# A change to a kernel

A Trainium2 kernel in Tile. Each change is traced through the code before it is run; then its result is given, and at the end why.

## The reference

~~~python
import math
import jax, jax.numpy as jnp
from jax import lax
import numpy as np
D_MODEL = 1024
BATCH = 1
SEQ = 512
DEPTH = 1
N_MEM = 256
D_FF = 2816
D_CONV = D_MODEL
CONV_WIDTH = 31
D_SGU = D_MODEL
SGU_GROUPS = 4
CHUNK = 128
X_HEADS = 4
X_HEAD_DIM = D_MODEL // X_HEADS
D_IN = 2 * D_CONV + 2 * D_SGU + 2 * D_MODEL
EPS_RMS = 1e-6
EPS_LN = 1e-5
kernel_name = "hybrid_conformer_gmlp_memxattn_block"
def rms_norm(x, g):
    xf = x.astype(jnp.float32)
    y = xf * lax.rsqrt(jnp.mean(xf * xf, axis=-1, keepdims=True) + EPS_RMS)
    return (y * g.astype(jnp.float32)).astype(x.dtype)
def layer_norm(x, g, b):
    xf = x.astype(jnp.float32)
    mu = jnp.mean(xf, axis=-1, keepdims=True)
    xc = xf - mu
    var = jnp.mean(xc * xc, axis=-1, keepdims=True)
    y = xc * lax.rsqrt(var + EPS_LN)
    return (y * g.astype(jnp.float32) + b.astype(jnp.float32)).astype(x.dtype)
def swiglu(x, w_gu, w_down):
    gu = x @ w_gu
    g, u = jnp.split(gu, 2, axis=-1)
    return (jax.nn.silu(g) * u) @ w_down
def causal_depthwise_conv(a, w, b):
    c = a.shape[-1]
    y = lax.conv_general_dilated(
        a, w.astype(a.dtype)[:, None, :],
        window_strides=(1,), padding=[(CONV_WIDTH - 1, 0)],
        dimension_numbers=("NWC", "WIO", "NWC"),
        feature_group_count=c)
    return y + b.astype(a.dtype)
def conformer_conv_branch(a_val, a_gate, conv_w, conv_b, ln_g, ln_b, w_a_out):
    a = a_val * jax.nn.sigmoid(a_gate)
    a = causal_depthwise_conv(a, conv_w, conv_b)
    a = jax.nn.silu(layer_norm(a, ln_g, ln_b))
    return a @ w_a_out
def spatial_gating_branch(u, v, ln_g, ln_b, sgu_w, sgu_b, w_b_out):
    bsz, s, _ = u.shape
    u = jax.nn.gelu(u)
    v = layer_norm(jax.nn.gelu(v), ln_g, ln_b)
    n_chunks = s // CHUNK
    gd = D_SGU // SGU_GROUPS
    vc = v.reshape(bsz, n_chunks, CHUNK, SGU_GROUPS, gd)
    mask = jnp.tril(jnp.ones((CHUNK, CHUNK), dtype=bool))
    w_s = jnp.where(mask[None], sgu_w, 0.0).astype(v.dtype)
    mixed = jnp.einsum("gts,bcsgd->bctgd", w_s, vc)
    mixed = mixed + jnp.transpose(sgu_b)[None, None, :, :, None].astype(v.dtype)
    out = u * mixed.reshape(bsz, s, D_SGU)
    return out @ w_b_out
def memory_cross_attention(xn, memn, w_q, w_kv, w_o):
    bsz, s, _ = xn.shape
    q = (xn @ w_q).reshape(bsz, s, X_HEADS, X_HEAD_DIM)
    kv = memn @ w_kv
    k, v = jnp.split(kv, 2, axis=-1)
    k = k.reshape(bsz, N_MEM, X_HEADS, X_HEAD_DIM)
    v = v.reshape(bsz, N_MEM, X_HEADS, X_HEAD_DIM)
    scores = jnp.einsum("bshd,bmhd->bhsm", q.astype(jnp.float32), k.astype(jnp.float32))
    p = jax.nn.softmax(scores * (1.0 / math.sqrt(X_HEAD_DIM)), axis=-1).astype(v.dtype)
    o = jnp.einsum("bhsm,bmhd->bshd", p, v).reshape(bsz, s, D_MODEL)
    return o @ w_o
def setup_inputs(seed: int = 0) -> dict:
    key = jax.random.key(seed)
    ks = jax.random.split(key, 32)
    def dense(k, shape, fan_in):
        return jax.random.normal(k, shape, jnp.float32) * (fan_in ** -0.5)
    def gain(k, shape):
        return 1.0 + 0.02 * jax.random.normal(k, shape, jnp.float32)
    def small(k, shape):
        return 0.02 * jax.random.normal(k, shape, jnp.float32)
    L = DEPTH
    return {
        "x": jax.random.normal(ks[0], (BATCH, SEQ, D_MODEL), jnp.float32),
        "mem": jax.random.normal(ks[1], (BATCH, N_MEM, D_MODEL), jnp.float32),
        "ffn1_norm": gain(ks[2], (L, D_MODEL)),
        "ffn1_w_gu": dense(ks[3], (L, D_MODEL, 2 * D_FF), D_MODEL),
        "ffn1_w_down": dense(ks[4], (L, D_FF, D_MODEL), D_FF),
        "mix_norm": gain(ks[5], (L, D_MODEL)),
        "w_in": dense(ks[6], (L, D_MODEL, D_IN), D_MODEL),
        "b_in": small(ks[7], (L, D_IN)),
        "conv_w": dense(ks[8], (L, CONV_WIDTH, D_CONV), CONV_WIDTH),
        "conv_b": small(ks[9], (L, D_CONV)),
        "conv_ln_g": gain(ks[10], (L, D_CONV)),
        "conv_ln_b": small(ks[11], (L, D_CONV)),
        "w_a_out": dense(ks[12], (L, D_CONV, D_MODEL), D_CONV),
        "sgu_ln_g": gain(ks[13], (L, D_SGU)),
        "sgu_ln_b": small(ks[14], (L, D_SGU)),
        "sgu_w": dense(ks[15], (L, SGU_GROUPS, CHUNK, CHUNK), CHUNK),
        "sgu_b": gain(ks[16], (L, SGU_GROUPS, CHUNK)),
        "w_b_out": dense(ks[17], (L, D_SGU, D_MODEL), D_SGU),
        "w_out": dense(ks[18], (L, D_MODEL, D_MODEL), D_MODEL),
        "xattn_norm": gain(ks[19], (L, D_MODEL)),
        "mem_norm": gain(ks[20], (L, D_MODEL)),
        "w_q": dense(ks[21], (L, D_MODEL, D_MODEL), D_MODEL),
        "w_kv": dense(ks[22], (L, D_MODEL, 2 * D_MODEL), D_MODEL),
        "w_o": dense(ks[23], (L, D_MODEL, D_MODEL), D_MODEL),
        "ffn2_norm": gain(ks[24], (L, D_MODEL)),
        "ffn2_w_gu": dense(ks[25], (L, D_MODEL, 2 * D_FF), D_MODEL),
        "ffn2_w_down": dense(ks[26], (L, D_FF, D_MODEL), D_FF),
        "final_norm": gain(ks[27], (D_MODEL,)),
    }
def reference(x, mem, ffn1_norm, ffn1_w_gu, ffn1_w_down, mix_norm, w_in, b_in,
              conv_w, conv_b, conv_ln_g, conv_ln_b, w_a_out,
              sgu_ln_g, sgu_ln_b, sgu_w, sgu_b, w_b_out, w_out,
              xattn_norm, mem_norm, w_q, w_kv, w_o,
              ffn2_norm, ffn2_w_gu, ffn2_w_down, final_norm):
    split_at = [D_CONV, 2 * D_CONV, 2 * D_CONV + D_SGU, 2 * D_CONV + 2 * D_SGU,
                2 * D_CONV + 2 * D_SGU + D_MODEL]
    h = x
    for l in range(DEPTH):
        h = h + 0.5 * swiglu(rms_norm(h, ffn1_norm[l]), ffn1_w_gu[l], ffn1_w_down[l])
        n = rms_norm(h, mix_norm[l])
        p = n @ w_in[l] + b_in[l]
        a_val, a_gate, b_u, b_v, g_a, g_b = jnp.split(p, split_at, axis=-1)
        y_a = conformer_conv_branch(a_val, a_gate, conv_w[l], conv_b[l],
                                    conv_ln_g[l], conv_ln_b[l], w_a_out[l])
        y_b = spatial_gating_branch(b_u, b_v, sgu_ln_g[l], sgu_ln_b[l],
                                    sgu_w[l], sgu_b[l], w_b_out[l])
        merged = jax.nn.sigmoid(g_a) * y_a + jax.nn.sigmoid(g_b) * y_b
        h = h + merged @ w_out[l]
        h = h + memory_cross_attention(rms_norm(h, xattn_norm[l]), rms_norm(mem, mem_norm[l]),
                                       w_q[l], w_kv[l], w_o[l])
        h = h + 0.5 * swiglu(rms_norm(h, ffn2_norm[l]), ffn2_w_gu[l], ffn2_w_down[l])
    return rms_norm(h, final_norm)
_drawn_inputs = setup_inputs
def setup_inputs(seed=0):
    import zlib
    import numpy as np
    out = dict(_drawn_inputs(seed))
    spreads = {}
    factors = {'ffn1_norm': 6.219,
     'mix_norm': 4.545,
     'b_in': 4.824,
     'conv_b': 16.87,
     'conv_ln_g': 49.438,
     'conv_ln_b': 47.773,
     'sgu_ln_g': 21.979,
     'sgu_ln_b': 22.479,
     'sgu_b': 8.0,
     'xattn_norm': 8.0,
     'mem_norm': 8.0,
     'ffn2_norm': 24.282,
     'final_norm': 30.436}
    for name, (base, spread) in spreads.items():
        noise = np.random.default_rng([zlib.crc32(name.encode()), seed]).standard_normal(out[name].shape)
        drawn = base * np.exp(spread * noise) if base else spread * noise
        out[name] = __import__('jax').numpy.asarray(drawn.astype(out[name].dtype))
    for name, factor in factors.items():
        out[name] = (out[name] * factor).astype(out[name].dtype)
    return out
~~~

## The kernel

This version passes the check below.

~~~python
import math
from collections import deque
from contextlib import ExitStack
import concourse.bass as bass
import concourse.tile as tile
from concourse import mybir
from concourse.masks import make_identity
from concourse._compat import with_exitstack
F32 = mybir.dt.float32
F32R = mybir.dt.float32r
AF = mybir.ActivationFunctionType
ALU = mybir.AluOpType
PSUM = bass.MemoryType.PSUM
P = 128
D = 1024
T = 512
NM = 256
DT = D // P
TT = T // P
MT = NM // P
DFF = 2816
FT = DFF // P
CW = 31
GROUPS = 4
GD = D // GROUPS
HEADS = 4
HD = D // HEADS
EPS_RMS = 1e-6
EPS_LN = 1e-5
MM_US, SPLIT_US, OP_US = 0.65, 1.14, 0.66
VECS = [("ffn1_norm", 8), ("mix_norm", 8), ("xattn_norm", 8), ("mem_norm", 8), ("ffn2_norm", 8),
        ("final_norm", 8), ("conv_b", 8), ("conv_ln_g", 8), ("conv_ln_b", 8), ("b_in", 32),
        ("conv_w", 8 * CW), ("sgu_b", GROUPS)]
VOFF, _o = {}, 0
for _n, _w in VECS:
    VOFF[_n] = _o
    _o += _w
NV = _o
@with_exitstack
def conformer_layer(ctx: ExitStack, tc: tile.TileContext, xT, memT, vecs, rows, w_gu1, w_dn1, w_in_f, w_in_t,
                    w_a, w_b, sgu_wT, w_out, w_q, w_k, w_v, w_o, w_gu2, w_dn2, outT):
    nc = tc.nc
    V, S, G, PE = nc.vector, nc.scalar, nc.gpsimd, nc.tensor
    const = ctx.enter_context(tc.tile_pool(name="const", bufs=1))
    wpool = ctx.enter_context(tc.tile_pool(name="wpool", bufs=1))
    tmp = ctx.enter_context(tc.tile_pool(name="tmp", bufs=1))
    big = ctx.enter_context(tc.tile_pool(name="big", bufs=1))
    ps = ctx.enter_context(tc.tile_pool(name="ps", bufs=6, space=PSUM))
    ps2 = ctx.enter_context(tc.tile_pool(name="ps2", bufs=2, space=PSUM))
    vec = const.tile([P, NV], F32, name="vec")
    h = const.tile([P, DT, T], F32, name="h")
    xhi = const.tile([P, DT, T], F32R, name="xhi")
    xlo = const.tile([P, DT, T], F32R, name="xlo")
    xh = [xhi[:, k, :] for k in range(DT)]
    xl = [xlo[:, k, :] for k in range(DT)]
    ident = const.tile([P, P], F32, name="ident")
    ones = const.tile([P, P], F32, name="ones")
    avg = const.tile([P, P], F32, name="avg")
    mhalf = const.tile([P, TT], F32, name="mhalf")
    make_identity(nc, ident)
    G.memset(ones, 1.0)
    G.memset(avg, 1.0 / D)
    G.memset(mhalf, -0.5)
    def col(name, i):
        return vec[:, VOFF[name] + i:VOFF[name] + i + 1]
    def ev(name, n=T, dt=F32):
        return tmp.tile([P, n], dt, tag="ev", name=name, bufs=5)
    def wfetch(srcs, name):
        raw = wpool.tile([P, 1024], F32, tag="raw", name=name, bufs=4)
        n = 0
        for src in srcs:
            m = src.shape[1] * src.shape[2]
            nc.sync.dma_start(out=raw[:, n:n + m], in_=src.rearrange("p k c -> p (k c)"))
            n += m
        return raw[:, :n]
    def wsplit(raw, c, name):
        n = raw.shape[1]
        hi = wpool.tile([P, 1024], F32R, tag="whi", name=name + "h", bufs=3)[:, :n]
        lo = wpool.tile([P, 1024], F32R, tag="wlo", name=name + "l", bufs=3)[:, :n]
        S.copy(out=hi, in_=raw)
        V.tensor_tensor(out=lo, in0=raw, in1=hi.bitcast(F32), op=ALU.subtract)
        return hi.rearrange("p (k c) -> p k c", c=c), lo.rearrange("p (k c) -> p k c", c=c)
    def wload(src, name):
        return wsplit(wfetch([src], name), src.shape[2], name)
    def mm3(out, whi, wlo, ahi, alo, start, stop):
        PE.matmul(out, whi, ahi, start=start, stop=False)
        PE.matmul(out, whi, alo, start=False, stop=False)
        PE.matmul(out, wlo, ahi, start=False, stop=stop)
    steps = deque()
    room = [None]
    def spend(us):
        if room[0] is not None:
            room[0] = min(room[0], 4.0) - us
            while steps and room[0] > 0:
                used = next(steps[0], None)
                if used is None:
                    steps.popleft()
                else:
                    room[0] -= used
    def spend_all():
        while steps:
            for _ in steps.popleft():
                pass
        room[0] = None
    def new_ps(name):
        return ps.tile([P, T], F32, tag="mm", name=name)
    def part(acc, wsrc, ahi, alo, k0, k1, name):
        nk = wsrc.shape[1]
        whi, wlo = wload(wsrc[:, k0:k1, :], f"{name}w{k0}")
        for k in range(k0, k1):
            mm3(acc, whi[:, k - k0, :], wlo[:, k - k0, :], ahi[k], alo[k], k == 0, k == nk - 1)
        spend(SPLIT_US - MM_US * (k1 - k0) * acc.shape[1] / T)
    def linear(wsrc, ahi, alo, name, n=T):
        nk = wsrc.shape[1]
        acc = new_ps(name)[:, :n]
        for k0 in range(0, nk, 8):
            part(acc, wsrc, ahi, alo, k0, min(nk, k0 + 8), name)
        return acc
    def linear_pair(wsrcs, ahi, alo, name):
        accs = [new_ps(f"{name}{i}") for i in range(2)]
        for k0 in range(0, DT, DT // 2):
            ks = slice(k0, k0 + DT // 2)
            whi, wlo = wsplit(wfetch([w[:, ks, :] for w in wsrcs], f"{name}w{k0}"), P, f"{name}w{k0}")
            for k in range(k0, k0 + DT // 2):
                for i in range(2):
                    c = i * DT // 2 + k - k0
                    mm3(accs[i], whi[:, c, :], wlo[:, c, :], ahi[k], alo[k], k == 0, k == DT - 1)
        return accs
    def linear_rows(wsrc, ahi, alo, ntok, name):
        nk = wsrc.shape[1]
        accs = [new_ps(f"{name}{t}") for t in range(ntok)]
        for k0 in range(0, nk, 2):
            whi, wlo = wload(wsrc[:, k0:k0 + 2, :], f"{name}w{k0}")
            for k in (k0, k0 + 1):
                for t in range(ntok):
                    a_h, a_l = ahi[k][:, t * P:(t + 1) * P], alo[k][:, t * P:(t + 1) * P]
                    PE.matmul(accs[t], a_h, whi[:, k - k0, :], start=k == 0, stop=False)
                    PE.matmul(accs[t], a_h, wlo[:, k - k0, :], start=False, stop=False)
                    PE.matmul(accs[t], a_l, whi[:, k - k0, :], start=False, stop=k == nk - 1)
            spend(SPLIT_US - MM_US * 2 * ntok)
        return accs
    def split(hi, lo, src):
        S.copy(out=hi, in_=src)
        V.tensor_tensor(out=lo, in0=src, in1=hi.bitcast(F32), op=ALU.subtract)
    def split_scaled(hi, lo, src, g):
        S.activation(hi, src, AF.Copy, scale=g)
        V.scalar_tensor_tensor(out=lo, in0=src, scalar=g, in1=hi.bitcast(F32), op0=ALU.mult, op1=ALU.subtract)
    def add_square(acc, src, first):
        if first:
            S.activation(acc, src, AF.Square)
        else:
            sq = ev("sq", acc.shape[1])
            S.activation(sq, src, AF.Square)
            V.tensor_tensor(out=acc, in0=acc, in1=sq, op=ALU.add)
    def pow_mhalf(ms, n, name):
        r = tmp.tile([P, TT], F32, tag="rcol", name=name, bufs=3)[:, :n]
        G.tensor_tensor(out=r, in0=ms, in1=mhalf[:, :n], op=ALU.pow)
        return r
    def rstat(accs, n, eps, name, copy=True):
        nt = n // P
        pc = ps2.tile([P, T], F32, tag="st", name=name + "c")[:, :nt]
        for t in range(nt):
            for i, acc in enumerate(accs):
                PE.matmul(pc[:, t:t + 1], acc[:, t * P:(t + 1) * P], avg[:, 0:1], start=i == 0, stop=i == len(accs) - 1)
        ms = tmp.tile([P, TT], F32, tag="ms", name=name + "m", bufs=2)[:, :nt]
        V.tensor_scalar(out=ms, in0=pc, scalar1=eps, scalar2=None, op0=ALU.add)
        rc = pow_mhalf(ms, nt, name + "r")
        dg = ev(name + "d", n)
        for t in range(nt):
            V.tensor_scalar(out=dg[:, t * P:(t + 1) * P], in0=ident, scalar1=rc[:, t:t + 1], scalar2=None, op0=ALU.mult)
        pb = ps2.tile([P, T], F32, tag="st", name=name + "b")[:, :n]
        PE.matmul(pb, ones, dg, start=True, stop=True)
        if not copy:
            return rc, pb
        rb = tmp.tile([P, n], F32, tag=f"rb{n}", name=name + "rb", bufs=1)
        S.copy(out=rb, in_=pb)
        return rc, rb
    def split_x(m, g):
        split_scaled(xhi[:, m, :], xlo[:, m, :], h[:, m, :], col(g, m))
    def prep(m, g, acc):
        split_x(m, g)
        add_square(acc, h[:, m, :], m == 0)
    def new_acc(name):
        return tmp.tile([P, T], F32, tag="acc", name=name, bufs=1)
    def slot(name, dt=F32):
        return big.tile([P, T], dt, tag="s", name=name, bufs=50)
    def pair(name):
        return slot(name + "h", F32R), slot(name + "l", F32R)
    def gate_up(pg, pu, rb, j):
        g1 = ev("g1")
        V.tensor_tensor(out=g1, in0=pg, in1=rb, op=ALU.mult)
        s1 = ev("s1")
        S.activation(s1, g1, AF.Silu)
        u1 = ev("u1")
        V.tensor_tensor(out=u1, in0=pu, in1=rb, op=ALU.mult)
        f = ev("f")
        V.tensor_tensor(out=f, in0=s1, in1=u1, op=ALU.mult)
        hi, lo = pair(f"f{j}")
        split(hi, lo, f)
        return hi, lo
    def ffn_up(w_gu, rb, first=()):
        f = [gate_up(pg, pu, rb, j) for j, (pg, pu) in enumerate(first)]
        for j in range(len(first), FT):
            pg = linear(w_gu[j], xh, xl, f"g{j}")
            pu = linear(w_gu[FT + j], xh, xl, f"u{j}")
            f.append(gate_up(pg, pu, rb, j))
        return [a for a, _ in f], [b for _, b in f]
    def add_half(m, pd, ts=slice(0, T)):
        V.scalar_tensor_tensor(out=h[:, m, ts], in0=pd, scalar=0.5, in1=h[:, m, ts], op0=ALU.mult, op1=ALU.add)
    HF = DT // 2
    raws = []
    for k in range(DT):
        nc.sync.dma_start(out=h[:, k, :], in_=xT[:, k, :])
        if k == 0:
            nc.sync.dma_start(out=vec, in_=vecs)
        if k % 2 == 0:
            j, k0 = k // 2 % 2, k // HF * HF
            raws.append(wfetch([w_gu1[j][:, k0:k0 + HF, :], w_gu1[FT + j][:, k0:k0 + HF, :]], f"first{k}"))
    firsts = [(new_ps(f"fg{j}"), new_ps(f"fu{j}")) for j in range(2)]
    ws = []
    for k in range(DT):
        split_x(k, "ffn1_norm")
        if k % HF < 2:
            ws.append(wsplit(raws[len(ws)], P, f"first{k}"))
        if k % HF == 0:
            continue
        for kk in (k - 1, k) if k % HF == 1 else (k,):
            for j in range(2):
                whi, wlo = ws[kk // HF * 2 + j]
                for i in range(2):
                    c = i * HF + kk % HF
                    mm3(firsts[j][i], whi[:, c, :], wlo[:, c, :], xh[kk], xl[kk], kk == 0, kk == DT - 1)
    acc = new_acc("acc0")
    for k in range(DT):
        add_square(acc, h[:, k, :], k == 0)
    _, rb = rstat([acc], T, EPS_RMS, "n1")
    fh, fl = ffn_up(w_gu1, rb, firsts)
    mh, ml = [], []
    macc = tmp.tile([P, NM], F32, tag="macc", name="macc", bufs=1)
    def mem_operands(k0):
        raw = wfetch([memT[:, k0:k0 + HF, :]], f"mem{k0}")
        for k in range(HF):
            if k % 2 == 0:
                hi, lo = pair(f"m{k0 + k}")
            c = slice(k % 2 * NM, (k % 2 + 1) * NM)
            m = raw[:, k * NM:(k + 1) * NM]
            split_scaled(hi[:, c], lo[:, c], m, col("mem_norm", k0 + k))
            add_square(macc, m, k0 + k == 0)
            mh.append(hi[:, c])
            ml.append(lo[:, c])
    acc = new_acc("acc1")
    for m in range(DT):
        add_half(m, linear(w_dn1[m], fh, fl, f"d{m}"))
        add_square(acc, h[:, m, :], m == 0)
        if m in (2, 4):
            mem_operands((m - 2) // 2 * HF)
    mrc, mrb = rstat([macc], NM, EPS_RMS, "nm")
    kts = []
    def key(m):
        if m % 2 == 0:
            kts.append(slot(f"kt{m}"))
        pk = linear(w_k[m], mh, ml, f"pk{m}", n=NM)
        V.tensor_tensor(out=kts[-1][:, m % 2 * NM:(m % 2 + 1) * NM], in0=pk, in1=mrb, op=ALU.mult)
        spend(OP_US / 2)
    for m in range(6):
        key(m)
        if m == 1:
            _, rb = rstat([acc], T, EPS_RMS, "n2")
            for k in range(DT):
                t = ev("xn")
                V.scalar_tensor_tensor(out=t, in0=h[:, k, :], scalar=col("mix_norm", k), in1=rb, op0=ALU.mult,
                                       op1=ALU.mult)
                split(xh[k], xl[k], t)
    csum = slot("csum")
    aps, cv = [], []
    def conv(i0):
        cs = [slot(f"cv{i0 + n}") for n in range(2)]
        cv.extend(cs)
        for back in range(CW):
            for n in range(2):
                i = i0 + n
                o, w = cs[n][:, back:], col("conv_w", i * CW + CW - 1 - back)
                if back == 0:
                    S.activation(o, aps[i], AF.Identity, scale=w, bias=col("conv_b", i))
                else:
                    V.scalar_tensor_tensor(out=o, in0=aps[i][:, :T - back], scalar=w, in1=o, op0=ALU.mult, op1=ALU.add)
                    yield OP_US
        if i0 == 0:
            V.tensor_tensor(out=csum, in0=cs[0], in1=cs[1], op=ALU.add)
        else:
            for n in range(2):
                V.tensor_tensor(out=csum, in0=csum, in1=cs[n], op=ALU.add)
        yield OP_US
    room[0] = 0
    for i in range(DT):
        pv = linear(w_in_f[i], xh, xl, f"av{i}")
        pg = linear(w_in_f[DT + i], xh, xl, f"ag{i}")
        g1 = ev("ag1")
        S.activation(g1, pg, AF.Sigmoid, bias=col("b_in", 8 + i))
        ap = slot(f"ap{i}")
        V.scalar_tensor_tensor(out=ap, in0=pv, scalar=col("b_in", i), in1=g1, op0=ALU.add, op1=ALU.mult)
        aps.append(ap)
        spend(OP_US)
        if i % 2:
            steps.append(conv(i - 1))
    wsr = slot("wsr")
    nc.gpsimd.dma_start(out=wsr, in_=sgu_wT.rearrange("s g t -> s (g t)"))
    wsr3 = wsr.rearrange("s (g t) -> s g t", g=GROUPS)
    G.affine_select(out=wsr3, in_=wsr3, compare_op=ALU.is_ge, fill=0.0, base=0, pattern=[[0, GROUPS], [1, P]],
                    channel_multiplier=-1)
    wsh, wsl = pair("ws")
    split(wsh, wsl, wsr)
    def row(i, half, name):
        t = slot(name)
        nc.gpsimd.dma_start(out=t, in_=rows[i:i + 1, half * T:(half + 1) * T].partition_broadcast(P))
        return t
    def token_major(which):
        out = [[None, None] for _ in range(TT)]
        for half in range(2):
            br = row(which, half, f"br{which}{half}")
            accs = linear_rows(w_in_t[2 * which + half], xh, xl, TT, f"r{which}{half}")
            for t in range(TT):
                o = slot(f"uv{which}{half}{t}")
                V.tensor_tensor(out=o, in0=accs[t], in1=br, op=ALU.add)
                S.activation(o, o, AF.Gelu_apprx_tanh)
                out[t][half] = o
            spend(TT * OP_US)
        return out
    vb = token_major(1)
    gr = [row(2, i, f"gr{i}") for i in range(2)]
    bb = [row(3, i, f"bb{i}") for i in range(2)]
    def norm_v():
        for t in range(TT):
            st = tmp.tile([P, 2, 6], F32, tag="st6", name="st", bufs=2)
            for half in range(2):
                V.bn_stats(out=st[:, half, :], in_=vb[t][half])
                yield OP_US
            mv = tmp.tile([P, 2], F32, tag="mv", name="mv", bufs=2)
            V.bn_aggr(out=mv, in_=st)
            va = tmp.tile([P, 1], F32, tag="va", name="va", bufs=2)
            V.tensor_scalar(out=va, in0=mv[:, 1:2], scalar1=EPS_LN, scalar2=None, op0=ALU.add)
            rs = pow_mhalf(va, 1, "rs")
            for half in range(2):
                V.scalar_tensor_tensor(out=vb[t][half], in0=vb[t][half], scalar=mv[:, 0:1], in1=gr[half],
                                       op0=ALU.subtract, op1=ALU.mult)
                yield OP_US
            for half in range(2):
                V.scalar_tensor_tensor(out=vb[t][half], in0=vb[t][half], scalar=rs, in1=bb[half], op0=ALU.mult,
                                       op1=ALU.add)
                yield OP_US
    steps.appendleft(norm_v())
    ub = token_major(0)
    def split_v(half, t):
        vh, vl = pair("v")
        split(vh, vl, vb[t][half])
        spend(OP_US)
        return vh, vl
    def mix(half, t, vh, vl):
        pm = new_ps("pm")
        for g2 in range(2):
            gs = slice(g2 * GD, (g2 + 1) * GD)
            ws = slice((2 * half + g2) * P, (2 * half + g2 + 1) * P)
            mm3(pm[:, gs], wsh[:, ws], wsl[:, ws], vh[:, gs], vl[:, gs], True, True)
        for g2 in range(2):
            gs = slice(g2 * GD, (g2 + 1) * GD)
            V.scalar_tensor_tensor(out=ub[t][half][:, gs], in0=pm[:, gs], scalar=col("sgu_b", 2 * half + g2),
                                   in1=ub[t][half][:, gs], op0=ALU.add, op1=ALU.mult)
        spend(OP_US)
    obh, obl = [], []
    def transposed_u(k):
        pt = ps2.tile([P, T], F32, tag="st", name="pt")
        for t in range(TT):
            PE.transpose(pt[:, t * P:(t + 1) * P], ub[t][k // 4][:, (k % 4) * P:(k % 4 + 1) * P], ident)
        hi, lo = pair(f"ob{k}")
        split(hi, lo, pt)
        obh.append(hi)
        obl.append(lo)
        spend(OP_US)
    vts = [[None, None], [None, None]]
    def value(half):
        accs = linear_rows(w_v[half], mh, ml, MT, f"pv{half}")
        for t in range(MT):
            vts[t][half] = slot(f"vt{half}{t}")
            S.activation(vts[t][half], accs[t], AF.Copy, scale=mrc[:, t:t + 1])
    nv = split_v(0, 0)
    rest = [lambda m=m: key(m) for m in range(6, DT)] + [lambda: value(0), lambda: None, lambda: value(1)]
    for m in range(DT):
        if m < len(rest):
            rest[m]()
        v = nv
        if m + 1 < DT:
            nv = split_v((m + 1) // TT, (m + 1) % TT)
        mix(m // TT, m % TT, *v)
        if m >= TT:
            transposed_u(m - TT)
    for k in range(TT, DT):
        transposed_u(k)
    tb = []
    for m in range(DT):
        pg = linear(w_in_f[3 * DT + m], xh, xl, f"gb{m}")
        g1 = ev("gb1")
        S.activation(g1, pg, AF.Sigmoid, bias=col("b_in", 24 + m))
        py = linear(w_b[m], obh, obl, f"yb{m}")
        tb.append(slot(f"tb{m}"))
        V.tensor_tensor(out=tb[m], in0=py, in1=g1, op=ALU.mult)
        spend(OP_US)
    def gate_a(m):
        pg = linear(w_in_f[2 * DT + m], xh, xl, f"ga{m}")
        g1 = slot(f"sga{m}")
        S.activation(g1, pg, AF.Sigmoid, bias=col("b_in", 16 + m))
        return g1
    sga = [gate_a(m) for m in range(2)]
    spend_all()
    pmean = ps2.tile([P, T], F32, tag="st", name="pmean")
    PE.matmul(pmean, avg, csum, start=True, stop=True)
    mean = ev("mean")
    S.copy(out=mean, in_=pmean)
    csq = new_acc("csq")
    for i in range(DT):
        V.tensor_tensor(out=cv[i], in0=cv[i], in1=mean, op=ALU.subtract)
        add_square(csq, cv[i], i == 0)
    _, rln = rstat([csq], T, EPS_LN, "nc")
    sga += [gate_a(m) for m in range(2, DT)]
    aah, aal = [], []
    for i in range(DT):
        V.tensor_tensor(out=cv[i], in0=cv[i], in1=rln, op=ALU.mult)
        y = ev("lny")
        S.activation(y, cv[i], AF.Identity, scale=col("conv_ln_g", i), bias=col("conv_ln_b", i))
        sg = ev("lns")
        S.activation(sg, y, AF.Sigmoid)
        V.tensor_tensor(out=y, in0=y, in1=sg, op=ALU.mult)
        hi, lo = pair(f"aa{i}")
        split(hi, lo, y)
        aah.append(hi)
        aal.append(lo)
    mgh, mgl = [], []
    py01 = linear_pair([w_a[0], w_a[1]], aah, aal, "ya")
    for m in range(DT):
        py = py01[m] if m < 2 else linear(w_a[m], aah, aal, f"ya{m}")
        g1 = ev("ga1")
        V.tensor_tensor(out=g1, in0=py, in1=sga[m], op=ALU.mult)
        V.tensor_tensor(out=g1, in0=g1, in1=tb[m], op=ALU.add)
        hi, lo = pair(f"mg{m}")
        split(hi, lo, g1)
        mgh.append(hi)
        mgl.append(lo)
    for m in range(DT):
        po = linear(w_out[m], mgh, mgl, f"o{m}")
        if m == 0:
            acc = new_acc("acc2")
        V.tensor_tensor(out=h[:, m, :], in0=po, in1=h[:, m, :], op=ALU.add)
        prep(m, "xattn_norm", acc)
    rc, rb = rstat([acc], T, EPS_RMS, "n3")
    acc = new_acc("acc3")
    oh, ol = [], []
    scale = 1.0 / math.sqrt(HD)
    HT = HD // P
    kh, kl = [], []
    for i in range(DT // 2):
        hi, lo = pair(f"k{i}")
        split(hi, lo, kts[i])
        for c in (slice(0, NM), slice(NM, 2 * NM)):
            kh.append(hi[:, c])
            kl.append(lo[:, c])
    vh, vl = [[None, None], [None, None]], [[None, None], [None, None]]
    for half in range(2):
        for t in range(MT):
            vh[t][half], vl[t][half] = pair(f"vm{half}{t}")
            split(vh[t][half], vl[t][half], vts[t][half])
    def query(i):
        pq = linear(w_q[i], xh, xl, f"pq{i}")
        t = ev("qt")
        V.tensor_tensor(out=t, in0=pq, in1=rb, op=ALU.mult)
        hi, lo = pair(f"q{i}")
        split(hi, lo, t)
        return hi, lo
    def softmax(hd):
        out = []
        for t2 in range(0, TT, 2):
            sc = ps2.tile([P, 2, NM], F32, tag="st", name="sc")
            for u in range(2):
                ts = slice((t2 + u) * P, (t2 + u + 1) * P)
                for i in range(HT):
                    k = hd * HT + i
                    mm3(sc[:, u, :], q[k][0][:, ts], q[k][1][:, ts], kh[k], kl[k], i == 0, i == HT - 1)
            mx = tmp.tile([P, 4, 2], F32, tag="mx", name="mx", bufs=4)
            V.reduce_max(out=mx[:, 0, :], in_=sc, axis=mybir.AxisListType.X)
            V.tensor_scalar(out=mx[:, 1, :], in0=mx[:, 0, :], scalar1=-scale, scalar2=None, op0=ALU.mult)
            pr = slot("pr")
            for u in range(2):
                S.activation(pr[:, u * NM:(u + 1) * NM], sc[:, u, :], AF.Exp, scale=scale, bias=mx[:, 1, u:u + 1],
                             accum_out=mx[:, 2, u:u + 1])
            V.reciprocal(out=mx[:, 3, :], in_=mx[:, 2, :])
            for u in range(2):
                e = pr[:, u * NM:(u + 1) * NM]
                V.tensor_scalar(out=e, in0=e, scalar1=mx[:, 3, u:u + 1], scalar2=None, op0=ALU.mult)
                out.append(e)
        return out
    def transposed(pr):
        out = []
        for j in range(MT):
            pt = ps2.tile([P, T], F32, tag="st", name="ptt")
            for t in range(TT):
                PE.transpose(pt[:, t * P:(t + 1) * P], pr[t][:, j * P:(j + 1) * P], ident)
            hi, lo = pair("p")
            split(hi, lo, pt)
            out.append((hi, lo))
        return out
    def weighted(hd, p):
        for i in range(HT):
            k = hd * HT + i
            po = new_ps("po")
            kc = slice(k % 4 * P, (k % 4 + 1) * P)
            for j in range(MT):
                mm3(po, vh[j][k // 4][:, kc], vl[j][k // 4][:, kc], p[j][0], p[j][1], j == 0, j == MT - 1)
            hi, lo = pair(f"oo{k}")
            split(hi, lo, po)
            oh.append(hi)
            ol.append(lo)
    po = [None] * DT
    def attn_out(m, k0, k1):
        if k0 == 0:
            po[m] = new_ps(f"wo{m}")
        part(po[m], w_o[m], oh, ol, k0, k1, f"wo{m}")
        if k1 == DT:
            V.tensor_tensor(out=h[:, m, :], in0=po[m], in1=h[:, m, :], op=ALU.add)
            prep(m, "ffn2_norm", acc)
    q = {}
    def fill(i):
        if i < DT:
            q[i] = query(i)
        elif i == DT:
            attn_out(0, 0, 4)
        else:
            attn_out(i - DT, 0, 6)
    for i in range(3):
        fill(i)
    for hd in range(HEADS):
        pr = softmax(hd)
        fill(2 * hd + 3)
        p = transposed(pr)
        fill(2 * hd + 4)
        weighted(hd, p)
    attn_out(0, 4, 6)
    attn_out(3, 0, 6)
    attn_out(0, 6, 8)
    for m in range(1, 4):
        attn_out(m, 6, 8)
    for m in range(4, DT):
        attn_out(m, 0, 8)
    _, rb = rstat([acc], T, EPS_RMS, "n4")
    fh, fl = ffn_up(w_gu2, rb)
    acc = new_acc("acc4")
    last = DT - 1
    for m in range(last):
        add_half(m, linear(w_dn2[m], fh, fl, f"d{m}"))
        add_square(acc, h[:, m, :], m == 0)
        S.activation(h[:, m, :], h[:, m, :], AF.Copy, scale=col("final_norm", m))
    ws = [wload(w_dn2[last][:, k0:min(FT, k0 + 8), :], f"dl{k0}") for k0 in range(0, FT, 8)]
    for i in range(2):
        ts = slice(i * T // 2, (i + 1) * T // 2)
        pd = new_ps(f"dl{i}")[:, :T // 2]
        for k in range(FT):
            whi, wlo = ws[k // 8]
            mm3(pd, whi[:, k % 8, :], wlo[:, k % 8, :], fh[k][:, ts], fl[k][:, ts], k == 0, k == FT - 1)
        add_half(last, pd, ts)
        sq = ev("sq", T // 2)
        S.activation(sq, h[:, last, ts], AF.Square)
        _, pb = rstat([acc[:, ts], sq], T // 2, EPS_RMS, f"nf{i}", copy=False)
        S.activation(h[:, last, ts], h[:, last, ts], AF.Copy, scale=col("final_norm", last))
        for m0, m1 in ((0, 3), (3, 6), (6, DT)):
            V.tensor_tensor(out=h[:, m0:m1, ts], in0=h[:, m0:m1, ts],
                            in1=pb.unsqueeze(1).to_broadcast([P, m1 - m0, T // 2]), op=ALU.mult)
            nc.sync.dma_start(out=outT[:, m0:m1, ts], in_=h[:, m0:m1, ts])
def kernel(**inputs):
    import numpy as np
    import concourse.bacc as bacc
    from concourse.bass_utils import run_bass_kernel_spmd
    a = {k: np.asarray(v) for k, v in inputs.items()}
    def feat(v, n):
        return v.reshape(n, P).T
    def cols(w):
        k, n = w.shape
        return np.ascontiguousarray(w.reshape(k // P, P, n // P, P).transpose(2, 1, 0, 3))
    def wide(w):
        k, n = w.shape
        return np.ascontiguousarray(w.reshape(k // P, P, n // T, T).transpose(2, 1, 0, 3))
    def tokT(x):
        n = x.shape[0]
        return np.ascontiguousarray(x.reshape(n, DT, P).transpose(2, 1, 0))
    w_in, b_in = a["w_in"][0], a["b_in"][0]
    parts = {n: feat(a[n].reshape(-1), DT) for n in ("ffn1_norm", "mix_norm", "xattn_norm", "mem_norm", "ffn2_norm",
                                                     "final_norm", "conv_b", "conv_ln_g", "conv_ln_b")}
    parts["b_in"] = feat(np.concatenate([b_in[:2 * D], b_in[4 * D:]]), 32)
    parts["conv_w"] = a["conv_w"][0].reshape(CW, DT, P).transpose(2, 1, 0).reshape(P, DT * CW)
    parts["sgu_b"] = a["sgu_b"][0].T
    arrays = {
        "xT": tokT(a["x"][0]),
        "memT": tokT(a["mem"][0]),
        "vecs": np.ascontiguousarray(np.concatenate([parts[n] for n, _ in VECS], axis=1)),
        "rows": np.ascontiguousarray(np.stack([b_in[2 * D:3 * D], b_in[3 * D:4 * D], a["sgu_ln_g"][0], a["sgu_ln_b"][0]])),
        "w_gu1": cols(a["ffn1_w_gu"][0]),
        "w_dn1": cols(a["ffn1_w_down"][0]),
        "w_in_f": cols(np.concatenate([w_in[:, :2 * D], w_in[:, 4 * D:]], axis=1)),
        "w_in_t": wide(w_in[:, 2 * D:4 * D]),
        "w_a": cols(a["w_a_out"][0]),
        "w_b": cols(a["w_b_out"][0]),
        "sgu_wT": np.ascontiguousarray(a["sgu_w"][0].transpose(2, 0, 1)),
        "w_out": cols(a["w_out"][0]),
        "w_q": cols(a["w_q"][0]),
        "w_k": cols(a["w_kv"][0][:, :D]),
        "w_v": wide(a["w_kv"][0][:, D:]),
        "w_o": cols(a["w_o"][0]),
        "w_gu2": cols(a["ffn2_w_gu"][0]),
        "w_dn2": cols(a["ffn2_w_down"][0]),
    }
    nc = bacc.Bacc("TRN2", target_bir_lowering=False, num_devices=1)
    args = [nc.dram_tensor(n, v.shape, F32, kind="ExternalInput").ap() for n, v in arrays.items()]
    out = nc.dram_tensor("outT", [P, DT, T], F32, kind="ExternalOutput").ap()
    with tile.TileContext(nc, schedule_with_timeline_sim=True) as tc:
        conformer_layer(tc, *args, out)
    r = run_bass_kernel_spmd(nc, [arrays], core_ids=[0])
    y = np.asarray(r.results[0]["outT"])
    return np.ascontiguousarray(y.transpose(2, 1, 0).reshape(1, T, D))
~~~

## The check

Each version is built for the chip and then run in the instruction-level simulator with its race detector on. The run must end, and the outputs must be finite and agree with the reference within bounds. A version can fail by a data race, a semaphore race, a deadlock, NaN or inf, wrong values, a read of memory that it has not written, or a refusal by the build. The simulator fills memory that was never written with NaN and refuses most reads of bytes that still belong to an earlier tile. Tile gives a tile its slot at its first write; tiles of one tag take their slots in the order in which the code first writes them, while other ready work may be reordered; a deadlock over slots is found when the kernel is built.

## Change 1, to the kernel above

~~~diff
--- before.py
+++ after.py
@@ -86,22 +86,24 @@
         PE.matmul(out, whi, ahi, start=start, stop=False)
         PE.matmul(out, whi, alo, start=False, stop=False)
         PE.matmul(out, wlo, ahi, start=False, stop=stop)
-    steps = deque()
+    soon, later = deque(), deque()
     room = [None]
     def spend(us):
         if room[0] is not None:
             room[0] = min(room[0], 4.0) - us
-            while steps and room[0] > 0:
+            while (soon or later) and room[0] > 0:
+                steps = soon or later
                 used = next(steps[0], None)
                 if used is None:
                     steps.popleft()
-                else:
-                    room[0] -= used
-    def spend_all():
+                    continue
+                room[0] -= used
+                if steps is later and len(steps) > 1:
+                    steps[0], steps[1] = steps[1], steps[0]
+    def finish(steps):
         while steps:
             for _ in steps.popleft():
                 pass
-        room[0] = None
     def new_ps(name):
         return ps.tile([P, T], F32, tag="mm", name=name)
     def part(acc, wsrc, ahi, alo, k0, k1, name):
@@ -272,24 +274,20 @@
                                        op1=ALU.mult)
                 split(xh[k], xl[k], t)
     csum = slot("csum")
-    aps, cv = [], []
-    def conv(i0):
-        cs = [slot(f"cv{i0 + n}") for n in range(2)]
-        cv.extend(cs)
+    aps, cv, done = [], {}, []
+    def conv(i):
+        c = slot(f"cv{i}")
+        cv[i] = c
         for back in range(CW):
-            for n in range(2):
-                i = i0 + n
-                o, w = cs[n][:, back:], col("conv_w", i * CW + CW - 1 - back)
-                if back == 0:
-                    S.activation(o, aps[i], AF.Identity, scale=w, bias=col("conv_b", i))
-                else:
-                    V.scalar_tensor_tensor(out=o, in0=aps[i][:, :T - back], scalar=w, in1=o, op0=ALU.mult, op1=ALU.add)
-                    yield OP_US
-        if i0 == 0:
-            V.tensor_tensor(out=csum, in0=cs[0], in1=cs[1], op=ALU.add)
-        else:
-            for n in range(2):
-                V.tensor_tensor(out=csum, in0=csum, in1=cs[n], op=ALU.add)
+            o, w = c[:, back:], col("conv_w", i * CW + CW - 1 - back)
+            if back == 0:
+                S.activation(o, aps[i], AF.Identity, scale=w, bias=col("conv_b", i))
+            else:
+                V.scalar_tensor_tensor(out=o, in0=aps[i][:, :T - back], scalar=w, in1=o, op0=ALU.mult, op1=ALU.add)
+                yield OP_US
+        done.append(c)
+        if len(done) > 1:
+            V.tensor_tensor(out=csum, in0=done[0] if len(done) == 2 else csum, in1=c, op=ALU.add)
         yield OP_US
     room[0] = 0
     for i in range(DT):
@@ -301,8 +299,7 @@
         V.scalar_tensor_tensor(out=ap, in0=pv, scalar=col("b_in", i), in1=g1, op0=ALU.add, op1=ALU.mult)
         aps.append(ap)
         spend(OP_US)
-        if i % 2:
-            steps.append(conv(i - 1))
+        later.append(conv(i))
     wsr = slot("wsr")
     nc.gpsimd.dma_start(out=wsr, in_=sgu_wT.rearrange("s g t -> s (g t)"))
     wsr3 = wsr.rearrange("s (g t) -> s g t", g=GROUPS)
@@ -348,7 +345,7 @@
                 V.scalar_tensor_tensor(out=vb[t][half], in0=vb[t][half], scalar=rs, in1=bb[half], op0=ALU.mult,
                                        op1=ALU.add)
                 yield OP_US
-    steps.appendleft(norm_v())
+    soon.append(norm_v())
     ub = token_major(0)
     def split_v(half, t):
         vh, vl = pair("v")
@@ -382,8 +379,14 @@
         for t in range(MT):
             vts[t][half] = slot(f"vt{half}{t}")
             S.activation(vts[t][half], accs[t], AF.Copy, scale=mrc[:, t:t + 1])
+    finish(soon)
     nv = split_v(0, 0)
-    rest = [lambda m=m: key(m) for m in range(6, DT)] + [lambda: value(0), lambda: None, lambda: value(1)]
+    sgb = {}
+    def gate_b(m):
+        pg = linear(w_in_f[3 * DT + m], xh, xl, f"gb{m}")
+        sgb[m] = slot(f"sgb{m}")
+        S.activation(sgb[m], pg, AF.Sigmoid, bias=col("b_in", 24 + m))
+    rest = [lambda m=m: key(m) for m in range(6, DT)] + [lambda m=m: gate_b(m) for m in range(DT - 2)]
     for m in range(DT):
         if m < len(rest):
             rest[m]()
@@ -394,23 +397,20 @@
         if m >= TT:
             transposed_u(m - TT)
     for k in range(TT, DT):
+        if k % 2 == 0:
+            gate_b(TT + k // 2)
         transposed_u(k)
-    tb = []
     for m in range(DT):
-        pg = linear(w_in_f[3 * DT + m], xh, xl, f"gb{m}")
-        g1 = ev("gb1")
-        S.activation(g1, pg, AF.Sigmoid, bias=col("b_in", 24 + m))
         py = linear(w_b[m], obh, obl, f"yb{m}")
-        tb.append(slot(f"tb{m}"))
-        V.tensor_tensor(out=tb[m], in0=py, in1=g1, op=ALU.mult)
+        V.tensor_tensor(out=sgb[m], in0=py, in1=sgb[m], op=ALU.mult)
         spend(OP_US)
     def gate_a(m):
         pg = linear(w_in_f[2 * DT + m], xh, xl, f"ga{m}")
         g1 = slot(f"sga{m}")
         S.activation(g1, pg, AF.Sigmoid, bias=col("b_in", 16 + m))
         return g1
-    sga = [gate_a(m) for m in range(2)]
-    spend_all()
+    finish(later)
+    room[0] = None
     pmean = ps2.tile([P, T], F32, tag="st", name="pmean")
     PE.matmul(pmean, avg, csum, start=True, stop=True)
     mean = ev("mean")
@@ -420,7 +420,9 @@
         V.tensor_tensor(out=cv[i], in0=cv[i], in1=mean, op=ALU.subtract)
         add_square(csq, cv[i], i == 0)
     _, rln = rstat([csq], T, EPS_LN, "nc")
-    sga += [gate_a(m) for m in range(2, DT)]
+    sga = [gate_a(m) for m in range(DT)]
+    for half in range(2):
+        value(half)
     aah, aal = [], []
     for i in range(DT):
         V.tensor_tensor(out=cv[i], in0=cv[i], in1=rln, op=ALU.mult)
@@ -439,7 +441,7 @@
         py = py01[m] if m < 2 else linear(w_a[m], aah, aal, f"ya{m}")
         g1 = ev("ga1")
         V.tensor_tensor(out=g1, in0=py, in1=sga[m], op=ALU.mult)
-        V.tensor_tensor(out=g1, in0=g1, in1=tb[m], op=ALU.add)
+        V.tensor_tensor(out=g1, in0=g1, in1=sgb[m], op=ALU.add)
         hi, lo = pair(f"mg{m}")
         split(hi, lo, g1)
         mgh.append(hi)
~~~

### Trace

1. The diff by hunk.
 - Hunk 1: the deque `steps` becomes `soon` and `later`. `spend` prefers `soon` and swaps the first two entries of `later`. `spend_all` becomes `finish(steps)`.
 - Hunk 2: `conv` handles one channel block and `cv` becomes a dict. A list `done` drives the sum into `csum`. All are tiles of tag "s", 50 slots.
 - Hunk 3: `later.append(conv(i))` for every i.
 - Hunk 4: `norm_v` goes to `soon`.
 - Hunk 5: `finish(soon)` comes before `split_v(0, 0)`. `gate_b` is new and writes `sgb[m]` (tag "s") from an "mm" PSUM tile. `rest` drops `value`.
 - Hunk 6: `gate_b(TT + k // 2)` joins the tail of the transposes. The `w_b` loop multiplies into `sgb[m]` in place. `finish(later)` and `room[0] = None` follow.
 - Hunk 7: all eight `gate_a`, then both `value` calls, come after `rstat` "nc".
 - Hunk 8: the merge reads `sgb[m]`.

2. Names. `steps` is local in `spend` and a parameter in `finish`. The three old users (`steps.append`, `steps.appendleft`, `spend_all`) are all replaced. `sgb` is bound before any `gate_b` call, and `tb` has no reader left. This closes.

3. Does the swap lose or stall a generator? `conv(i)` yields 30 times for back = 1..30 and once after the sum, 31 in all. With [c0, c1, c2], next(c0) and a swap give [c1, c0, c2]; next(c1) gives [c0, c1, c2]. When c0 returns None, it is popped and `continue` skips the swap. With c1 half done, c1 and c2 then alternate. At most two convolutions are started and unfinished. With one entry, `len(steps) > 1` blocks the swap. An empty `soon` is false, so `later` is taken. Every path either charges `room` or pops.

4. Are all `cv` written before the mean? back = 0 writes the whole tile with `S.activation(o, aps[i], ...)`, and later taps update `c[:, back:]`. `aps[i]` is appended before `conv(i)` is queued. `finish(later)` exhausts every generator before `cv[i]` is read for i = 0..7, so all eight keys exist.

5. Is `csum` read before it is written? The first finisher only appends. At the second, `in0=done[0]`, `in1=c` and `out=csum` form the first write. From the third on, `in0` is `csum`. Eight finishers give seven additions covering each tile once. Finishing order changes only rounding. `pmean` comes after `finish(later)`.

6. Does `split_v` read normalised `vb`? `finish(soon)` traces the rest of `norm_v`, so both `scalar_tensor_tensor` writes to each `vb[t][half]` precede the split in code order. The tile dependencies then order the engines.

7. Does `gate_b` run exactly once for each m? `rest` has 2 keys and m = 0..5, eight entries. The tail gives k = 4 → 6 and k = 6 → 7. All eight precede the `w_b` loop. They read `xh`/`xl`, which still hold the mix-normed operands: the next rewrite is `prep(m, "xattn_norm", acc)`, after `w_out`. Column `24 + m` is the old one. The multiply takes one PSUM input and one SBUF input, legal for the Vector engine, whose limit in the Trainium skill's PSUM page is one PSUM tensor input.

8. Does the delayed `value` lose its operands? `mh`/`ml` live in slots nothing else writes while held. `mrc` has tag "rcol" with 3 slots and is now held across the four `rs` tiles and the "nc" column. Slots come from a free pool, not by rotation; `kts` already outlives far more than 50 first writes of "s". With `mrc` holding one, two remain, and each `rs` is released after its two final `vb` writes. No `rs` needs `value`. This closes.

9. Do the 50 slots of "s" run out with the memory operands (8) held longer? First, token-major u: mem 8, kts 3, csum 1, ap plus cv at most 10 (two in flight, by step 3), ws 2, vb 8, gr/bb 4, ub 8, br 1 = 45.

10. Mix loop. After `finish(soon)`: 8+3+1+10+2+8+8 = 40. `split_v(0,0)` adds 2 and frees one vb: 41.
 - m = 0: key(6) opens `kt6`, 42; the next split peaks at 44 and leaves 43; the mix frees the old pair: 41.
 - m = 1: 40 at the end. m = 2 and 3: each ends at 40, with one sgb added per trip.
 - m = 4: gate 41, split peak 43, mix 40, `ob0` 42. m = 5 ends at 44.
 - m = 6: gate 45, split peak 47, mix 44, `ob2` 46.
 - m = 7: gate 47, mix and release of ws 43, `ob3` 45, then four ub tiles of half 0 go: 41.

11. Transposed tail.
 - k = 4: gate 42, pair 44. k = 5: 46.
 - k = 6: gate 47, pair 49.
 - k = 7: the pair would make 51 while four ub tiles of half 1 count as live.

 Is that a cycle? Their last readers are the four `PE.transpose` instructions into `pt`, a "st" PSUM tile, which need no "s" slot. `split(hi, lo, pt)` reads `pt` and so must follow those transposes anyway. The ub slots are free by then, and the real figure is 47+2-4 = 45 before the second tile's count, 47 at most afterwards. No wait leads back to the pair.

12. After that: mem 8, kts 4, csum 1, ap/cv 10, ob 16, sgb 8 = 47. The `w_b` loop opens only convolution tiles, already in the 10, and releases ob. After `finish(later)`, ap is gone: 29. Eight sga give about 37, and vts 41 before mem's 8 go: 32 with csum released. The aa loop adds 16 and frees 8 cv: 40. The mg loop replaces sga/sgb with pairs, two for two. All are under 50.

13. PSUM. `gate_b` holds one "mm" tile until its Sigmoid, and `pm` one; `value` holds two accumulators of six. Each is released by a read that needs at most an "s" slot, available by steps 10–12. Each tile has its own bank, so no group's start flag touches another's bits.

14. SBUF size. No tag gains buffers or a larger tile; `gb1` merely leaves the shared "ev" tag.

15. Forecast. The riskiest new access is the last `transposed_u` pair with memory operands still resident. It closes because `split(hi, lo, pt)` already follows the transposes that release ub. Next is `value` reading `mrc` late, closed by the free pool of three. No fault was found, so a pass is expected.

Verdict before the run: it passes the check (chance of passing: 90 in 100).

### Result

The version passed the check.

## Why change 1 passed

A near version gave wrong values:

~~~text
output 0 (1, 512, 1024): relative error 3.146e-01 (under 2e-2 is asked for); farthest at (0, 447, 43): 29.3300838470459 for -64.00222778320312
~~~

From that version to this one:

~~~diff
--- before.py
+++ after.py
@@ -87,22 +87,22 @@
         PE.matmul(out, whi, alo, start=False, stop=False)
         PE.matmul(out, wlo, ahi, start=False, stop=stop)
-    steps = deque()
+    soon, later = deque(), deque()
     room = [None]
     def spend(us):
         if room[0] is not None:
             room[0] = min(room[0], 4.0) - us
-            while steps and room[0] > 0:
+            while (soon or later) and room[0] > 0:
+                steps = soon or later
                 used = next(steps[0], None)
                 if used is None:
                     steps.popleft()
-                else:
-                    room[0] -= used
-                    if len(steps) > 1:
-                        steps[0], steps[1] = steps[1], steps[0]
-    def spend_all():
+                    continue
+                room[0] -= used
+                if steps is later and len(steps) > 1:
+                    steps[0], steps[1] = steps[1], steps[0]
+    def finish(steps):
         while steps:
             for _ in steps.popleft():
                 pass
-        room[0] = None
     def new_ps(name):
         return ps.tile([P, T], F32, tag="mm", name=name)
@@ -300,5 +300,5 @@
         aps.append(ap)
         spend(OP_US)
-        steps.append(conv(i))
+        later.append(conv(i))
     wsr = slot("wsr")
     nc.gpsimd.dma_start(out=wsr, in_=sgu_wT.rearrange("s g t -> s (g t)"))
@@ -346,5 +346,5 @@
                                        op1=ALU.add)
                 yield OP_US
-    steps.appendleft(norm_v())
+    soon.append(norm_v())
     ub = token_major(0)
     def split_v(half, t):
@@ -380,4 +380,5 @@
             vts[t][half] = slot(f"vt{half}{t}")
             S.activation(vts[t][half], accs[t], AF.Copy, scale=mrc[:, t:t + 1])
+    finish(soon)
     nv = split_v(0, 0)
     sgb = {}
@@ -409,5 +410,6 @@
         S.activation(g1, pg, AF.Sigmoid, bias=col("b_in", 16 + m))
         return g1
-    spend_all()
+    finish(later)
+    room[0] = None
     pmean = ps2.tile([P, T], F32, tag="st", name="pmean")
     PE.matmul(pmean, avg, csum, start=True, stop=True)
~~~

The easiest place to break is the read of `vb[t][half]` in `split_v`. Tile orders accesses as the code emits them, so every `norm_v` write must be emitted before the split that reads it. `norm_v` is a generator that `spend` advances only as budget allows.

In the near version `norm_v` sat at the left of the one deque, but `steps[0], steps[1] = steps[1], steps[0]` ran after each yield. It therefore alternated with a convolution. During `token_major(0)` the budget is 8 × 4.06 − 2 × 2.64 = 27.2 us, about 41 steps of 0.66. About half went to `norm_v`, which needs 24 yields, and nothing drained the rest before `split_v`. Some splits were emitted before the last normalising writes, so they correctly read values that were not fully normalised: no race, finite wrong output.

The farthest error is at token 447, in block t = 3, the last that `norm_v` treats. That fits, but the message does not name the tile, so the exact block and write are likely only.

In this version `steps = soon or later` gives `norm_v` priority, the swap applies only to `later`, and `finish(soon)` before `split_v(0, 0)` emits all remaining writes. The kernel before the change was protected by `appendleft` with no swap: 15.84 us of work within that 27.2. The rule comes from the code and Tile's ordering.

On a chip. No chip run of this version is shown, and a pass in the simulator leaves that open.

The trace in hindsight. The forecast was right. Step 6 decided it: every `norm_v` write is emitted before the split, which is exactly what the near version lacked. Step 15 ranked the last `transposed_u` pair as the riskiest access instead, although the fault a near version really had was the one in step 6.

Step 11, "45 before the second tile's count": 49 − 4 = 45 stands before either tile of the pair; it is 46 before the second and 47 after.

Step 13, "no group's start flag touches another's bits": in `pm` the two `g2` groups share one tile and bank, and the second start clears the first group's bits. It is harmless, because the first group is complete and the flag clears bits, not data.

The pass shows that the slots suffice and that the late `mrc` read of step 8 causes no deadlock; it does not confirm each count of steps 9 to 12.

To carry over. When work in generators is interleaved under a budget, check that every write of a generator that a read needs is emitted in code order before that read; Tile orders what has been emitted, not what is still pending.
